# A change to a kernel

A Trainium2 kernel in raw Bass. Each change is traced through the code before it is run; then its result is given, and at the end why.

## The inputs

From the reference program:

~~~python
D_MODEL = 1024
BATCH = 1
SEQ = 256
DEPTH = 2
CONV_WIDTH = D_MODEL // 2
CONV_K = 3
N_HEADS = 8
QK_NOPE_DIM = 64
QK_ROPE_DIM = 32
V_HEAD_DIM = 64
QK_HEAD_DIM = QK_NOPE_DIM + QK_ROPE_DIM
Q_LORA_RANK = 256
KV_LORA_RANK = 128
ROPE_THETA = 10000.0
Q_BLOCK = 128
N_BRANCHES = 2
IN_COLS = 3 * CONV_WIDTH + Q_LORA_RANK + KV_LORA_RANK + QK_ROPE_DIM + N_BRANCHES * D_MODEL
N_EXPERTS = 16
N_GROUPS = 4
EXPERTS_PER_GROUP = N_EXPERTS // N_GROUPS
TOP_K = 2
D_EXPERT = 256
D_SHARED = 256
EPS = 1e-6
kernel_name = "hybrid_conv_mla_grouped_moe_adaln_encoder"
_drawn_inputs = setup_inputs
def setup_inputs(seed: int = 0) -> dict:
    key = jax.random.key(seed)
    ks = jax.random.split(key, 32)
    f32 = jnp.float32
    def nrm(k, shape, fan_in, mult=1.0):
        return jax.random.normal(k, shape, f32) * (mult * fan_in ** -0.5)
    def gain(k, shape):
        return 1.0 + 0.02 * jax.random.normal(k, shape, f32)
    x = jax.random.normal(ks[0], (BATCH, SEQ, D_MODEL), f32)
    c = jax.random.normal(ks[1], (BATCH, D_MODEL), f32)
    offset = jax.random.randint(ks[2], (BATCH, 1), 0, SEQ, dtype=jnp.int32)
    positions = jnp.broadcast_to(jnp.arange(SEQ, dtype=jnp.int32)[None, :], (BATCH, SEQ)) + offset
    L = DEPTH
    return {
        'x': x,
        'c': c,
        'positions': positions,
        'w_ada': nrm(ks[3], (L, D_MODEL, 6 * D_MODEL), D_MODEL, 0.5),
        'b_ada': 0.01 * jax.random.normal(ks[4], (L, 6 * D_MODEL), f32),
        'g_mix': gain(ks[5], (L, D_MODEL)),
        'g_ffn': gain(ks[6], (L, D_MODEL)),
        'w_in': nrm(ks[7], (L, D_MODEL, IN_COLS), D_MODEL),
        'conv_w': nrm(ks[8], (L, CONV_K, CONV_WIDTH), CONV_K),
        'g_q_a': gain(ks[9], (L, Q_LORA_RANK)),
        'w_uq': nrm(ks[10], (L, Q_LORA_RANK, N_HEADS * QK_HEAD_DIM), Q_LORA_RANK),
        'g_kv_a': gain(ks[11], (L, KV_LORA_RANK)),
        'w_ukv': nrm(ks[12], (L, KV_LORA_RANK, N_HEADS * (QK_NOPE_DIM + V_HEAD_DIM)), KV_LORA_RANK),
        'g_qn': gain(ks[13], (L, QK_HEAD_DIM)),
        'g_kn': gain(ks[14], (L, QK_HEAD_DIM)),
        'w_conv_out': nrm(ks[15], (L, CONV_WIDTH, D_MODEL), CONV_WIDTH),
        'w_attn_out': nrm(ks[16], (L, N_HEADS * V_HEAD_DIM, D_MODEL), N_HEADS * V_HEAD_DIM),
        'w_o': nrm(ks[17], (L, D_MODEL, D_MODEL), D_MODEL),
        'w_router': nrm(ks[18], (D_MODEL, N_EXPERTS), D_MODEL),
        'b_router': 0.01 * jax.random.normal(ks[19], (N_EXPERTS,), f32),
        'w_e_gate': nrm(ks[20], (L, N_EXPERTS, D_MODEL, D_EXPERT), D_MODEL),
        'w_e_up': nrm(ks[21], (L, N_EXPERTS, D_MODEL, D_EXPERT), D_MODEL),
        'w_e_down': nrm(ks[22], (L, N_EXPERTS, D_EXPERT, D_MODEL), D_EXPERT),
        'w_s_gate': nrm(ks[23], (L, D_MODEL, D_SHARED), D_MODEL),
        'w_s_up': nrm(ks[24], (L, D_MODEL, D_SHARED), D_MODEL),
        'w_s_down': nrm(ks[25], (L, D_SHARED, D_MODEL), D_SHARED),
    }
def setup_inputs(seed=0):
    import zlib
    import numpy as np
    out = dict(_drawn_inputs(seed))
    spreads = {}
    factors = {'g_q_a': 8.0, 'g_kv_a': 5.121, 'g_qn': 8.0, 'g_kn': 8.0}
    for name, (base, spread) in spreads.items():
        noise = np.random.default_rng([zlib.crc32(name.encode()), seed]).standard_normal(out[name].shape)
        drawn = base * np.exp(spread * noise) if base else spread * noise
        out[name] = __import__('jax').numpy.asarray(drawn.astype(out[name].dtype))
    for name, factor in factors.items():
        out[name] = (out[name] * factor).astype(out[name].dtype)
    return out
~~~

## The kernel

This version passes the check below. Parts that the changes do not touch are left out, as marked.

~~~python
from contextlib import ExitStack
import numpy as np
import concourse.bass as bass
from concourse import mybir
from concourse.alu_op_type import AluOpType as ALU
ACT = mybir.ActivationFunctionType
AX = mybir.AxisListType
F32 = mybir.dt.float32
BF16 = mybir.dt.bfloat16
I32 = mybir.dt.int32
F32R = mybir.dt.float32r
P = 128
EPS = 1e-6
ROPE_THETA = 10000.0
BANK = 512
SLOTS = 64
# ... lines 17 to 20 left out
    def __init__(self, sem, per_layer=1):
        self.sem, self.per_layer = sem, per_layer
    def __call__(self, layer, n=1):
        return self.sem, layer * self.per_layer + n
def trunk(nc, x, c, positions, w_ada, b_ada, g_mix, g_ffn, w_in, conv_w, g_q_a, w_uq, g_kv_a, w_ukv,
          g_qn, g_kn, w_conv_out, w_attn_out, w_o, w_router, b_router, w_e_gate, w_e_up, w_e_down,
          w_s_gate, w_s_up, w_s_down, out):
    _, S, D = x.shape
# ... lines 29 to 31 left out
    E, F = w_e_gate.shape[1], w_e_gate.shape[3]
    DH = g_qn.shape[1]
    NH = w_uq.shape[2] // DH
    VD = w_attn_out.shape[1] // NH
    ND = w_ukv.shape[2] // NH - VD
# ... lines 37 to 40 left out
    T = S // P
    C = D // P
    NB = CW // P
    LAT = QR + KR + RD
    QB = QR // P
    PAIRS = E // 2
    GROUPS = S // SLOTS
    EXTRAS = 8
    assert 2 * S // SLOTS <= EXTRAS
    STEPS = PAIRS + 1
    ITERS = EXTRAS // 2 - 1
# ... lines 52 to 57 stand in the diff
    o_lat = 3 * CW
    o_ga = o_lat + LAT
    o_gb = o_ga + D
    with ExitStack() as ctx:
        def sb(name, shape, dt=F32):
            return ctx.enter_context(nc.sbuf_tensor(name, shape, dt))
        def signal(name, per_layer=1):
            return Signal(ctx.enter_context(nc.semaphore(name)), per_layer)
        ring = sb("ring", [P, RING, CHUNK])
        w_lat = sb("w_lat", [P, QB * NH * DH + NH * (ND + VD)])
        uq_sb = w_lat[:, 0:QB * NH * DH].rearrange("p (k n) -> p k n", k=QB)
        ukv_sb = w_lat[:, QB * NH * DH:]
        sdown_sb = sb("sdown_sb", [P, FC, D])
        router_sb = sb("router_sb", [P, C, E])
        x_sb = sb("x_sb", [P, T, D])
        gate_rows = sb("gate_rows", [P, 2, D])
        ada_row = sb("ada_row", [P, BANK])
        ada_bias = sb("ada_bias", [P, 2, BANK])
        mod_cols = sb("mod_cols", [P, 2, 3, 2 * C])
        gain = sb("gain", [P, 2, 2, C])
# ... lines 78 to 110 left out
        slot_weight = sb("slot_weight", [P, PAIRS + 1])
# ... lines 112 to 125 left out
        def part(a, *shape):
            n = int(np.prod(shape))
            names = "abcd"[:len(shape)]
            v = work[:, a:a + n]
            if len(shape) == 1:
                return v
            return v.rearrange(f"p ({' '.join(names)}) -> p {' '.join(names)}",
                               **{k: s for k, s in zip(names, shape)})
        xn = part(0, T, D)
        merged = part(0, C, S)
        cc_tmp = part(2048, 2, BANK)
        u = part(3072, NB, S + 2)
        yc = part(4104, NB, S)
        qk = part(5128, T, 2, NH, DH)
        sq = part(8200, 2 * NH, DH)
        lat_n = part(8200, T, QR + KR)
        ada_acc = part(3072, 4 * BANK)
        v_sb = part(9736, T, NH, VD)
        qkT = part(10760, 2, 2, S)
        tanh_b = part(11784, C, S)
        oT = part(13832, NH // 2, S)
        probs = part(14856, 2, T, S)
        rot_tmp = part(14856, 4, 2 * NH, HALF)
        probsT = part(15880, 2, T, S)
        latT = part(15880, QB + 1, S)
        tanh_a = part(16904, 2, BANK)
        unused = part(16904, T, QR + KR)
        angle = part(11784, 3, T, 2, HALF)
        rows = part(13832, P)
        c_rows = part(14200, P)[0:C, :]
        ids_i = part(14000, SLOTS).bitcast(I32)
        count_i = part(14100, E + 1).bitcast(I32)
        onehot = over("onehot", work_address(2048), [P, T, E, SLOTS])
        weighted = part(4096, T, E, SLOTS)
        combT = over("combT", work_address(6144), [P, PAIRS, S])
        y = w_lat[:, 0:D]
        y_masked = w_lat[:, D:2 * D]
        y_high = over("y_high", work_address(2048), [P, D])
        y_low = over("y_low", work_address(2048 + D), [P, D])
        combT_weighted = w_lat[:, 0:PAIRS * S].rearrange("p (j s) -> p j s", j=PAIRS)
        hE = part(8192, C, E, SLOTS)
# ... lines 167 to 173 stand in the diff
        x_low = over("x_low", work_address(0), [P, T, D])
        x_high = over("x_high", hT_end - 4 * C * S, [P, T, D])
        listing = part(4096, 2048)
        NF = E * (GROUPS - 1)
        LEAD = 32
        flags = listing[:, 0:NF]
        run_sums = [listing[:, 64 + k * 96:64 + k * 96 + LEAD + NF] for k in range(2)]
        match = listing[:, 256:256 + EXTRAS * NF].rearrange("p (k e g) -> p k e g", k=EXTRAS, e=E)
        is_expert = listing[:, 640:640 + EXTRAS * E].rearrange("p (k e) -> p k e", k=EXTRAS)
# ... lines 183 to 189 left out
        psum = ctx.enter_context(nc.psum_tensor("psum", [P, 8, BANK], F32))
# ... lines 191 to 197 left out
        sdown_loaded = signal("sdown_loaded")
# ... lines 199 to 266 left out
        weighted_ready = signal("weighted_onehot_ready")
# ... lines 268 to 270 left out
        s_act_ready = signal("shared_act_ready")
        s_down_psum = signal("shared_down_issued")
        gather_psum = signal("gathered_in_psum", 2 * C)
        hE_act = signal("gathered_by_scalar", C)
        hE_dve = signal("gathered_by_vector", C)
        combT_psum = signal("weighted_turned", 4)
        weights_read = signal("slot_weights_ready", 4)
        combT_ready = signal("combT_ready", 4)
# ... lines 279 to 327 left out
        def ada_chunks(s, parts=range(4)):
            w = w_ada[s // 3, :, (s % 3) * 4 * BANK:(s % 3 + 1) * 4 * BANK].rearrange("(c p) n -> p c n", p=P)
# ... lines 330 to 339 left out
        for l in range(L):
# ... lines 341 to 345 left out
            in_chunk(l, "ga0", o_ga, BANK, unit_psum(l, 12))
            ada_chunks(3 * l + 1, [0])
            in_chunk(l, "ga1", o_ga + BANK, BANK, unit_psum(l, 14))
            ada_chunks(3 * l + 1, [1, 2])
            in_chunk(l, "gb0", o_gb, BANK, unit_psum(l, 16))
            ada_chunks(3 * l + 1, [3])
            in_chunk(l, "gb1", o_gb + BANK, BANK, unit_psum(l, 18))
# ... lines 353 to 355 left out
            for i in range(2):
                chunk((f"wo{i}", l), [(C, 0, 0, w_o[l, :, i * BANK:(i + 1) * BANK].rearrange("(c p) n -> p c n", p=P))],
# ... lines 358 to 362 left out
            for i in range(STEPS + 1):
                for part_no in range(2 if i < STEPS else 0):
                    chunk(("gu", l, i, part_no),
                          [(C, k * C // 2, at, expert_rows(w, l, i, k, part_no * D // 2, D // 2))
                           for k in range(2) for at, w in ((0, w_e_gate), (F, w_e_up))],
                          gu_psum(l, 2 * i + 1 + part_no))
                if i:
                    if i <= PAIRS:
                        pieces = [(2 * FC, 0, 0, w_e_down[l, 2 * i - 2:2 * i].rearrange("e (c p) n -> p (e c) n", p=P))]
                    else:
                        pieces = [(2 * FC, k * FC, 0, expert_rows(w_e_down, l, PAIRS, k, 0, F)) for k in range(2)]
# ... lines 374 to 391 left out
        sh_of = lambda l, which: mod_cols[:, l % 2, 0, 0:C] if which == 0 else mod_cols[:, l % 2, 1, C:2 * C]
        block = ctx.enter_context(nc.Block())
        @block.sync
        def _(sp):
# ... lines 396 to 398 left out
            def load_further_extras(l):
# ... lines 400 to 403 left out
                with sp.Fori(0, ITERS) as j:
                    with sp.If(listed > 2 * j + 2):
                        sp.wait_ge(*down_psum(l, 2 * STEPS))
                        for k in range(2):
# ... lines 408 to 413 left out
                            dst = slots[2].rearrange("p (k n) -> p k n", k=2 * FC)
                            sp.dma_start(dst[:, k * FC:(k + 1) * FC, :],
# ... lines 416 to 420 left out
            for n, (pieces, _) in enumerate(chunks):
# ... lines 422 to 439 left out
                for l in range(L):
# ... lines 441 to 445 left out
                    if n == number["shared", l]:
                        if l:
                            sp.wait_ge(*s_down_psum(l - 1))
                        sp.dma_start(sdown_sb[:, :, :], w_s_down[l].rearrange("(c p) n -> p c n", p=P)) \
                            .then_inc(sdown_loaded.sem, 16)
# ... lines 451 to 455 left out
        def _(gp):
# ... lines 457 to 465 left out
            gp.affine_select(out=tri[:, :], in_=tri[:, :], compare_op=ALU.is_gt, fill=0.0, base=0,
# ... lines 467 to 478 left out
            def gates(l, which):
# ... lines 480 to 483 left out
                for j in range(2):
                    q = 32 * (first + j)
                    ins = gp.partition_broadcast(gate_rows[:, which, j * BANK:(j + 1) * BANK], ada_row[q:q + 1, :], P)
# ... lines 487 to 499 left out
        def _(act):
            def load_bias(s):
                if s >= 2:
                    act.wait_ge(*ada_row_ready(0, s - 1))
                for j in range(4):
                    a = ((s % 3) * 4 + j) * BANK
                    act.dma_start(ada_bias[32 * j:32 * j + 32, s % 2, :],
                                  b_ada[s // 3, a:a + BANK].partition_broadcast(32)) \
# ... lines 508 to 528 left out
            def mod_columns(s, bank):
                act.wait_ge(*ada_turned(0, s + 1))
                src = psum[:, bank, :].rearrange("p (b j r) -> p j b r", b=4, r=32)[:, :, :, 0]
                nc.scalar.activation(mod_cols[:, (s // 3) % 2, s % 3, :].rearrange("p (j b) -> p j b", b=4), src,
                                     ACT.Identity).then_inc(mod_ready.sem, 1)
                if s + 2 < 3 * L:
                    load_bias(s + 2)
            def square_x(l, which):
                if which:
                    act.wait_ge(*mix_added(l))
                elif l:
# ... lines 540 to 542 left out
                for t in range(T):
                    ins = nc.scalar.activation(xn[:, t, :], x_sb[:, t, :], ACT.Square, accum_out=sumsq[:, t, 0:1])
                ins.then_inc(x_squares.sem, 1)
            def modulate_half(l, which):
                act.wait_ge(*gain_ready(l, which + 1))
                for b in range(2):
                    act.wait_ge(*xnT_ready(l, 4 * which + b + 1))
                    for k in range(2):
                        q = 2 * b + k
                        ins = nc.scalar.activation(hT[:, q, :], psum[:, 3 + b, k * S:(k + 1) * S], ACT.Identity,
                                                   bias=sh_of(l, which)[:, q:q + 1],
                                                   scale=gain[:, l % 2, which, q:q + 1])
# ... lines 555 to 560 left out
            for l in range(L):
# ... lines 562 to 564 left out
                for t in range(T):
                    act.wait_ge(*lat_psum(l, t + 1))
                    nc.scalar.activation(unused[:, t, 0:QR], psum[:, 2 + t, 0:QR], ACT.Square,
                                         accum_out=sumsq[:, t, 0:1])
                    nc.scalar.activation(unused[:, t, QR:], psum[:, 2 + t, QR:QR + KR], ACT.Square,
                                         accum_out=sumsq[:, t, 1:2]).then_inc(lat_squares.sem, 1)
                def copy_cc(j):
                    act.wait_ge(*unit_psum(l, 2 * j + 1))
                    nc.scalar.activation(cc_tmp[:, j, :], psum[:, 0, :], ACT.Identity).then_inc(cc_ready.sem, 1)
                copy_cc(0)
                for t in range(T):
                    act.wait_ge(*latT_psum(l, t + 1))
                    for b in range(QB + 1):
                        g = col("g_q_a", l, b) if b < QB else col("g_kv_a", l, 0)
                        ins = nc.scalar.activation(latT[:, b, t * P:(t + 1) * P], psum[:, 4 + t, b * P:(b + 1) * P],
                                                   ACT.Identity, scale=g)
                    ins.then_inc(latT_ready.sem, 1)
                copy_cc(1)
                for n, (t, what, bank) in enumerate(((0, "q", 2), (0, "kv", 4), (1, "q", 6), (1, "kv", 2))):
                    act.wait_ge(*up_psum(l, n + 1))
                    if what == "q":
                        flat = qk[:, t, 0].rearrange("p h d -> p (h d)")
                        nc.scalar.activation(flat[:, 0:BANK], psum[:, bank, :], ACT.Identity)
                        nc.scalar.activation(flat[:, BANK:], psum[:, bank + 1, 0:NH * DH - BANK], ACT.Identity) \
                            .then_inc(qkv_copied.sem, 1)
                    else:
                        src = psum[:, bank:bank + 2, :].rearrange("p b (h d) -> p (b h) d", d=ND + VD)
                        nc.scalar.activation(qk[:, t, 1, :, 0:ND], src[:, :, 0:ND], ACT.Identity)
                        nc.scalar.activation(v_sb[:, t, :, :], src[:, :, ND:], ACT.Identity) \
# ... lines 594 to 601 left out
                def copy_ya(j):
                    act.wait_ge(*unit_psum(l, 7 + j))
                    nc.scalar.activation(merged[:, 2 * j:2 * j + 2, :].rearrange("p c s -> p (c s)"),
                                         psum[:, j % 2, :], ACT.Identity, scale=0.5).then_inc(ya_ready.sem, 1)
# ... lines 606 to 624 left out
                def copy_qkT(h):
# ... lines 626 to 628 left out
                    nc.scalar.activation(qkT[0:DH, h % 2].rearrange("p a s -> p (a s)"), psum[0:DH, 2, :],
                                         ACT.Identity).then_inc(qkT_ready.sem, 1)
                copy_qkT(0)
                for h in range(NH):
# ... lines 633 to 637 left out
                    for t in range(T):
                        ins = nc.scalar.activation(probs[:, h % 2, t, :], psum[:, 4 + h % 2, t * S:(t + 1) * S], ACT.Exp,
                                                   bias=bias_m[:, h % 2, t:t + 1], scale=SCALE,
                                                   accum_out=denom[:, h % 2, t:t + 1])
# ... lines 642 to 649 left out
                    nc.scalar.activation(probsT[:, h % 2].rearrange("p a s -> p (a s)"), psum[:, 6, :],
                                         ACT.Identity).then_inc(pT_ready.sem, 1)
# ... lines 652 to 657 left out
                nc.scalar.activation(router_out[0:E, :], psum[0:E, 5, 0:S], ACT.Identity).then_inc(router_copied.sem, 1)
                act.wait_ge(*routerT_psum(l))
                nc.scalar.activation(r_small[:, 0, :], psum[:, 6, 0:T * E], ACT.Exp, scale=-1.0) \
                    .then_inc(router_exp.sem, 1)
                act.wait_ge(*s_gate_psum(l))
                nc.scalar.activation(s_tanh.rearrange("p c s -> p (c s)"), psum[:, 4, :], ACT.Tanh, scale=0.5) \
                    .then_inc(s_tanh_ready.sem, 1)
                act.wait_ge(*s_up_psum(l))
                act.wait_ge(*masked_ready(l))
                nc.scalar.activation(x_high[:, :, :], x_masked, ACT.Identity).then_inc(high_ready.sem, 1)
                for n in range(0, 2 * C, 2):
# ... lines 669 to 687 stand in the diff
                    nc.scalar.activation(y_high[:, :], y_masked, ACT.Identity).then_inc(y_high_ready.sem, 1)
                for i in range(STEPS + 1):
                    if i < STEPS:
# ... lines 691 to 696 stand in the diff
                            .then_inc(aT_ready.sem, 1)
                        if i in (4, 5):
                            act.wait_ge(*first_gathered(l, i - 3))
                            for m in range(C // 2):
                                q = (i - 4) * C // 2 + m
                                ins = nc.scalar.activation(hE[:, q, 0:2, :].rearrange("p e s -> p (e s)"),
                                                           psum[:, 7, m * P:(m + 1) * P], ACT.Identity,
                                                           bias=sh_of(l, 1)[:, q:q + 1],
                                                           scale=gain[:, l % 2, 1, q:q + 1])
                            ins.then_inc(first_tokens.sem, 1)
                        elif i == 6:
                            act.wait_ge(*first_turned(l))
                            nc.scalar.activation(combT_weighted_x, psum[:, 7, 0:S], ACT.Identity,
                                                 accum_out=slot_weight[:, PAIRS:]).then_inc(first_weights.sem, 1)
# ... lines 711 to 715 left out
                with act.Fori(0, ITERS) as j:
                    with act.If(listed > 2 * j + 2):
                        act.wait_ge(x_gathered.sem, j + before + 1)
                        for q in range(0, C, 2):
                            ins = nc.scalar.activation(hE[:, q, 0:2, :].rearrange("p e s -> p (e s)"),
                                                       psum[:, 4 + q % 2, (q // 2) * P:(q // 2 + 1) * P],
                                                       ACT.Identity, bias=sh_of(l, 1)[:, q:q + 1],
                                                       scale=gain[:, l % 2, 1, q:q + 1])
                        ins.then_inc(x_tokens_act.sem, 1)
                        act.wait_ge(x_turned.sem, j + before + 1)
                        nc.scalar.activation(combT_weighted_x, psum[:, 6, 0:S], ACT.Identity,
                                             accum_out=slot_weight[:, PAIRS:]).then_inc(x_weights.sem, 1)
# ... lines 728 to 731 left out
                        nc.scalar.activation(aT.rearrange("p c s -> p (c s)"), psum[:, 6, 0:FC * P],
                                             ACT.Identity).then_inc(x_aT.sem, 1)
                        act.wait_ge(x_down.sem, j + before + 1)
                        act.wait_ge(x_weights.sem, j + before + 1)
                        nc.scalar.activation(y[:, 0:BANK], psum[:, 4, :], ACT.Identity,
                                             scale=slot_weight[:, PAIRS:]).then_inc(x_y_act.sem, 1)
                        act.wait_ge(x_y_masked.sem, j + before + 1)
                        nc.scalar.activation(y_high[:, :], y_masked, ACT.Identity).then_inc(x_y_high.sem, 1)
        @block.vector
        def _(ve):
# ... lines 742 to 767 left out
            turn = 1.5 * 2.0 ** 23
# ... lines 769 to 774 left out
            link(nc.vector.tensor_scalar(angle[:, 2], angle[:, 1], turn, None, ALU.add))
            link(nc.vector.tensor_scalar(angle[:, 1], angle[:, 2], -turn, None, ALU.add))
# ... lines 777 to 783 left out
            def mean_squares(l, n, outs):
                for k, (dst, src, width) in enumerate(outs):
# ... lines 786 to 788 left out
            def norm_x(l, which):
                ve.wait_ge(*x_squares(l, which + 1))
                mean_squares(l, 5 if which else 1, [(mean_sq[:, 0:T], sumsq[:, :, 0], D)])
# ... lines 792 to 794 left out
            def add_bias(s, bank):
                ve.wait_ge(*(ada_in_psum(s // 3, s % 3) if s % 3 else ada_products_done(s // 3, 4)))
                ve.wait_ge(bias_loaded[s % 2].sem, 64 * (s // 2 + 1))
                if s:
# ... lines 799 to 801 left out
                    elif s % 3 == 2:
                        ve.wait_ge(*gate_ready(s // 3, 1))
                nc.vector.tensor_tensor(ada_row[:, :], psum[:, bank, :], ada_bias[:, s % 2, :], ALU.add) \
                    .then_inc(ada_row_ready.sem, 1)
            def gains(s):
# ... lines 807 to 809 left out
                nc.vector.scalar_tensor_tensor(out=gain[:, l % 2, which, :], in0=sc_of(l, which), scalar=1.0,
# ... lines 811 to 813 left out
            def modulate_half(l, which):
                for b in range(2, 4):
                    ve.wait_ge(*xnT_ready(l, 4 * which + b + 1))
                    for k in range(2):
                        q = 2 * b + k
                        ins = nc.vector.tensor_scalar(hT[:, q, :], psum[:, 3 + b, k * S:(k + 1) * S],
                                                      gain[:, l % 2, which, q:q + 1], sh_of(l, which)[:, q:q + 1],
# ... lines 821 to 828 left out
            for l in range(L):
# ... lines 830 to 911 left out
                for h in range(NH):
# ... lines 913 to 929 left out
                    elif h < 6:
# ... lines 931 to 950 left out
                def add_gated(which, sig, order, done, first=0):
                    ve.wait_ge(*gate_ready(l, which + 1))
                    for n, (t, half) in enumerate(order):
# ... lines 954 to 956 left out
                        xs = x_sb[:, t, half * BANK:(half + 1) * BANK]
                        link(nc.vector.tensor_tensor(tmp, psum[:, 2 * t + half, :],
                                                     gate_rows[:, which, half * BANK:(half + 1) * BANK], ALU.mult))
# ... lines 960 to 985 left out
                def first_ranks(values, groups, n, rank):
# ... lines 987 to 991 left out
                    nc.vector.tensor_tensor(a, vj, vi, ALU.is_gt)
# ... lines 993 to 1027 left out
                flat_act = s_act.rearrange("p c s -> p (c s)")
                link(nc.vector.scalar_tensor_tensor(out=flat_act, in0=s_tanh.rearrange("p c s -> p (c s)"), scalar=1.0,
                                                    in1=psum[:, 4, :], op0=ALU.add, op1=ALU.mult))
                nc.vector.scalar_tensor_tensor(out=flat_act, in0=flat_act, scalar=0.5, in1=psum[:, 5, :],
                                               op0=ALU.mult, op1=ALU.mult).then_inc(s_act_ready.sem, 1)
                ve.wait_ge(*onehot_ready(l))
                for t in range(T):
                    ins = nc.vector.tensor_tensor(weighted[:, t], onehot[:, t].bitcast(F32),
                                                  combine[:, t, :].unsqueeze(2).broadcast_to([P, E, SLOTS]), ALU.mult)
                ins.then_inc(weighted_ready.sem, 1)
                for n in range(1, 2 * C, 2):
# ... lines 1039 to 1050 stand in the diff
                    for k in range(2):
                        nc.vector.memset(run_sums[k][:, 0:LEAD], 0.0)
                    link(nc.vector.tensor_tensor(f3, lengths[:, :].unsqueeze(2).broadcast_to([P, E, GROUPS - 1]),
                                                 count_up[:, 1:GROUPS].unsqueeze(1).broadcast_to([P, E, GROUPS - 1]),
                                                 ALU.is_gt))
                    link(nc.vector.tensor_copy(run_sums[0][:, LEAD:], flags))
                    a, b, shift = run_sums[0], run_sums[1], 1
                    while shift < NF:
                        link(nc.vector.tensor_tensor(b[:, LEAD:], a[:, LEAD:], a[:, LEAD - shift:LEAD - shift + NF],
# ... lines 1060 to 1093 left out
                for i in range(STEPS + 1):
# ... lines 1095 to 1106 left out
                        ins.then_inc(first_weighted.sem, 1)
                    if i == 7:
                        ve.wait_ge(*first_weights(l))
                        nc.vector.tensor_scalar(combT[:, 0, :], combT_weighted_x, 0.0, None, ALU.is_gt) \
                            .then_inc(first_combT.sem, 1)
                    if i < STEPS:
                        ve.wait_ge(*tanh_ready(l, i + 1))
                        a = e_act[:, i % 2, :]
                        link(nc.vector.scalar_tensor_tensor(out=a, in0=e_tanh[:, i % 2, :], scalar=1.0,
# ... lines 1116 to 1121 stand in the diff
                        nc.vector.tensor_scalar(y[:, BANK:], psum[:, 6, :], slot_weight[:, i - 1:i], None, ALU.mult) \
                            .then_inc(y_dve.sem, 1)
                        ve.wait_ge(*y_dve(l, i))
                        ve.wait_ge(*y_act(l, i))
                        if i >= 2:
                            ve.wait_ge(*y_high_ready(l, i - 1))
                        nc.vector.tensor_scalar(y_masked.bitcast(I32), y.bitcast(I32), HIGH_BITS, None,
                                                ALU.bitwise_and).then_inc(y_masked_ready.sem, 1)
                        ve.wait_ge(*y_masked_ready(l, i))
# ... lines 1131 to 1134 left out
                with ve.Fori(0, ITERS) as j:
                    with ve.If(listed > 2 * j + 2):
# ... lines 1137 to 1148 left out
                        for q in range(1, C, 2):
                            ins = nc.vector.tensor_scalar(hE[:, q, 0:2, :].rearrange("p e s -> p (e s)"),
                                                          psum[:, 4 + q % 2, (q // 2) * P:(q // 2 + 1) * P],
                                                          gain[:, l % 2, 1, q:q + 1], sh_of(l, 1)[:, q:q + 1],
# ... lines 1153 to 1155 left out
                        nc.vector.tensor_scalar(combT[:, 0, :], combT_weighted_x, 0.0, None, ALU.is_gt) \
# ... lines 1157 to 1167 left out
                        nc.vector.tensor_scalar(y[:, BANK:], psum[:, 5, :], slot_weight[:, PAIRS:], None, ALU.mult) \
# ... lines 1169 to 1178 left out
        def _(pe):
            def turn(dst, src):
                return nc.tensor.transpose(dst, src, ident[0:src.shape[0], 0:src.shape[0]])
            def ada_products(s, bank):
                for i in range(4):
                    pe.wait_ge(*loaded(("ada", s, i)))
                    w = slot(("ada", s, i), 2)
                    for k in range(2):
                        q = 2 * i + k
                        for j in range(4):
                            ins = nc.tensor.matmul(psum[32 * j:32 * j + 32, bank, :], c_act[:, q, :],
                                                   w[:, k, j * BANK:(j + 1) * BANK], start=q == 0, stop=q == C - 1)
                    ins.then_inc(ada_products_done.sem, 1)
            def ada_reduce(s, bank):
                pe.wait_ge(*ada_scaled(s // 3, 4 * (s % 3)))
                for j in range(4):
                    ins = nc.tensor.matmul(psum[32 * j:32 * j + 32, bank, :], ones_f[:, :],
                                           ada_acc[:, j * BANK:(j + 1) * BANK], start=True, stop=True)
                ins.then_inc(ada_in_psum.sem, 1)
            def ada_turn(s, bank):
                pe.wait_ge(*ada_row_ready(0, s + 1))
                for b in range(4):
                    ins = turn(psum[:, bank, b * P:(b + 1) * P], ada_row[:, b * P:(b + 1) * P])
                ins.then_inc(ada_turned.sem, 1)
            def turn_x(l, which):
                pe.wait_ge(*xn_ready(l, which + 1))
                for b in range(4):
                    for k in range(2):
                        for t in range(T):
                            q = 2 * b + k
                            ins = turn(psum[:, 3 + b, k * S + t * P:k * S + (t + 1) * P], xn[:, t, q * P:(q + 1) * P])
# ... lines 1210 to 1237 left out
            turn(psum[:, 5, 0:C], c_rows).then_inc(c_psum.sem, 1)
# ... lines 1239 to 1241 left out
            turn(psum[:, 6, 0:NROWS], rows[0:NROWS, :]).then_inc(cols_psum.sem, 1)
            ada_turn(0, 7)
            for l in range(L):
# ... lines 1245 to 1259 left out
                for t in range(T):
                    pe.wait_ge(*lat_ready(l, t + 1))
                    for b in range(QB + 1):
                        ins = turn(psum[:, 4 + t, b * P:(b + 1) * P], lat_n[:, t, b * P:(b + 1) * P])
# ... lines 1264 to 1266 left out
                def up_q(t, bank):
                    for a, n in ((0, BANK), (BANK, NH * DH - BANK)):
                        for q in range(QB):
                            ins = nc.tensor.matmul(psum[:, bank + a // BANK, 0:n], latT[:, q, t * P:(t + 1) * P],
                                                   uq_sb[:, q, a:a + n], start=q == 0, stop=q == QB - 1)
                    ins.then_inc(up_psum.sem, 1)
                def up_kv(t, bank):
                    for a in range(2):
                        ins = nc.tensor.matmul(psum[:, bank + a, :], latT[:, QB, t * P:(t + 1) * P],
                                               ukv_sb[:, a * BANK:(a + 1) * BANK], start=True, stop=True)
# ... lines 1277 to 1294 left out
                def turn_qk(h):
                    if h:
                        pe.wait_ge(*qkT_ready(l, h))
                    for a in range(2):
                        for t in range(T):
                            ins = turn(psum[0:DH, 2, a * S + t * P:a * S + (t + 1) * P], qk[:, t, a, h, :])
                    ins.then_inc(qkT_psum.sem, 1)
                def turn_probs(h):
# ... lines 1303 to 1305 left out
                    for k in range(T):
                        for t in range(T):
                            ins = turn(psum[:, 6, k * S + t * P:k * S + (t + 1) * P],
# ... lines 1309 to 1323 left out
                for h in range(NH):
# ... lines 1325 to 1340 left out
                    elif h == 5:
# ... lines 1342 to 1352 left out
                for half in range(2):
                    if half:
                        ada_reduce(3 * l + 2, 4)
                    pe.wait_ge(*loaded((f"wo{half}", l)))
                    w = slot((f"wo{half}", l), C)
                    for t in range(T):
                        for q in range(C):
                            ins = nc.tensor.matmul(psum[:, 2 * t + half, :], merged[:, q, t * P:(t + 1) * P], w[:, q, :],
                                                   start=q == 0, stop=q == C - 1)
                        ins.then_inc(mix_psum.sem, 1)
                        if half and t == 0:
# ... lines 1364 to 1378 left out
                def shared_block(m, bank, sig=None):
                    for q in range(C):
                        ins = nc.tensor.matmul(psum[:, bank, (m % FC) * S:(m % FC + 1) * S], w[:, q, m * P:(m + 1) * P],
# ... lines 1382 to 1386 left out
                for t in range(T):
                    ins = turn(psum[:, 6, t * E:(t + 1) * E], router_out[0:E, t * P:(t + 1) * P])
                ins.then_inc(routerT_psum.sem, 1)
                shared_block(1, 4, s_gate_psum)
                shared_block(2, 5)
                pe.wait_ge(*chosen(l))
                if l + 1 < L:
                    pe.wait_ge(*mod_ready(0, 3 * l + 4))
                nc.tensor.matmul(psum[:, 7, 0:E], tri[:, :], sel_b[:, 0, :], start=True, stop=True)
                nc.tensor.matmul(psum[:, 7, E:2 * E], ones[:, :], sel_b[:, 0, :], start=True, stop=False)
                nc.tensor.matmul(psum[:, 7, E:2 * E], tri[:, :], sel_b[:, 1, :], start=False, stop=True)
                nc.tensor.matmul(psum[:, 7, 2 * E:3 * E], ones[:, :], sel_b[:, 0, :], start=True, stop=False)
# ... lines 1399 to 1445 stand in the diff
                        pe.wait_ge(*loaded(("gu", l, i, part_no)))
                        w = ring[:, number["gu", l, i, part_no] % RING, :].rearrange("p (k c n) -> p k c n", k=2, n=BANK)
                        for m in range(C // 2):
                            q = part_no * C // 2 + m
                            for k in range(2):
                                ins = nc.tensor.matmul(psum[k * SLOTS:(k + 1) * SLOTS, 4 + i % 2, :],
                                                       hE[:, q, (2 * i + k) % E, :], w[:, k, m, :], start=q == 0,
                                                       stop=q == C - 1)
                        ins.then_inc(gu_psum.sem, 1)
                def turn_act(i):
# ... lines 1456 to 1463 stand in the diff
                def down(i):
                    pe.wait_ge(*loaded(("down", l, i)))
                    pe.wait_ge(*aT_ready(l, i + 1))
# ... lines 1467 to 1474 stand in the diff
                        pe.wait_ge(*first_weights(l))
                    for half in range(2):
                        for q in range(FC):
                            for k in range(2):
                                ins = nc.tensor.matmul(psum[k * SLOTS:(k + 1) * SLOTS, 7 - half, :],
                                                       aT[:, q, k * SLOTS:(k + 1) * SLOTS],
                                                       w[:, k * FC + q, half * BANK:(half + 1) * BANK],
                                                       start=q == 0, stop=q == FC - 1)
                        ins.then_inc(down_psum.sem, 1)
                def add_tokens(i):
                    pe.wait_ge(*combT_ready(l, 4))
# ... lines 1486 to 1489 left out
                    for t in range(T):
                        for half in range(2):
                            for part_y in (y_high, y_low):
                                ins = nc.tensor.matmul(psum[:, 2 * t + half, :], combT[:, i % PAIRS, t * P:(t + 1) * P],
                                                       part_y[:, half * BANK:(half + 1) * BANK], start=False,
                                                       stop=i == STEPS - 1 and part_y is y_low)
                    ins.then_inc(added_psum.sem, 1)
                def first_extras(i):
                    pe.wait_ge(*y_act(l, i - 1))
                    if i < 6:
                        pe.wait_ge(*first_onehot(l))
                        for m in range(C // 2):
                            q = (i - 4) * C // 2 + m
                            for t in range(T):
                                for part_x in (x_high, x_low):
                                    ins = nc.tensor.matmul(psum[:, 7, m * P:(m + 1) * P],
                                                           part_x[:, t, q * P:(q + 1) * P],
                                                           onehot_x[:, t].rearrange("p e s -> p (e s)"),
                                                           start=t == 0 and part_x is x_high,
                                                           stop=t == T - 1 and part_x is x_low)
                        ins.then_inc(first_gathered.sem, 1)
                    else:
                        pe.wait_ge(*first_weighted(l))
                        for t in range(T):
                            ins = turn(psum[:, 7, t * P:(t + 1) * P], weighted_x[:, t].rearrange("p e s -> p (e s)"))
                        ins.then_inc(first_turned.sem, 1)
# ... lines 1516 to 1521 stand in the diff
                        add_tokens(i - 2)
                    if i in (4, 5, 6):
                        first_extras(i)
                    if 1 <= i <= STEPS:
                        down(i - 1)
                pe.wait_ge(*extras_ready(l))
                listed = pe.value_load(n_extras[0:1, 0:1], min_val=0, max_val=EXTRAS)
                before = pe.value_load(passes_before[0:1, 0:1], min_val=0, max_val=L * ITERS)
                first = number["down", l, PAIRS] - 2
                with pe.Fori(0, ITERS) as j:
                    with pe.If(listed > 2 * j + 2):
                        pe.wait_ge(x_onehot.sem, j + before + 1)
                        for q in range(C):
                            for t in range(T):
                                for part_x in (x_high, x_low):
                                    ins = nc.tensor.matmul(psum[:, 4 + q % 2, (q // 2) * P:(q // 2 + 1) * P],
                                                           part_x[:, t, q * P:(q + 1) * P],
                                                           onehot_x[:, t].rearrange("p e s -> p (e s)"),
                                                           start=t == 0 and part_x is x_high,
                                                           stop=t == T - 1 and part_x is x_low)
                        ins.then_inc(x_gathered.sem, 1)
                        pe.wait_ge(x_weighted.sem, j + before + 1)
                        for t in range(T):
                            ins = turn(psum[:, 6, t * P:(t + 1) * P], weighted_x[:, t].rearrange("p e s -> p (e s)"))
# ... lines 1546 to 1556 left out
                        for q in range(FC):
                            ins = turn(psum[:, 6, q * P:(q + 1) * P], e_act[:, 0, q * P:(q + 1) * P])
                        ins.then_inc(x_aT_psum.sem, 1)
                        pe.wait_ge(x_aT.sem, j + before + 1)
                        w = ring[:, (first + 2) % RING, :].rearrange("p (k n) -> p k n", k=2 * FC)
                        for half in range(2):
                            for q in range(FC):
                                for k in range(2):
                                    ins = nc.tensor.matmul(psum[k * SLOTS:(k + 1) * SLOTS, 4 + half, :],
                                                           aT[:, q, k * SLOTS:(k + 1) * SLOTS],
                                                           w[:, k * FC + q, half * BANK:(half + 1) * BANK],
                                                           start=q == 0, stop=q == FC - 1)
# ... lines 1569 to 1572 left out
                        for t in range(T):
                            for half in range(2):
                                for part_y in (y_high, y_low):
                                    ins = nc.tensor.matmul(psum[:, 2 * t + half, :], combT[:, 0, t * P:(t + 1) * P],
                                                           part_y[:, half * BANK:(half + 1) * BANK], start=False,
                                                           stop=True, skip_group_check=True)
                        ins.then_inc(x_free.sem, 1)
                turn(psum[:, 4, 0:P], ident[:, :]).then_inc(moe_psum.sem, 1)
# ... lines 1581 to 1597 left out
~~~

## The check

Each version is built for the chip and then run in the instruction-level simulator with its race detector on. The run must end, and the outputs must be finite and agree with the reference within bounds. A version can fail by a data race, a semaphore race, a deadlock, NaN or inf, wrong values, a read of memory that it has not written, or a refusal by the build. The simulator fills memory that was never written with NaN and refuses most reads of bytes that still belong to an earlier tile. The race detector takes semaphore waits and drains, with what follows from them, as order. Queue order serves between TensorE's matmuls and transposes, except in the row-tile case below; on another engine it does not order a compute instruction's write after an earlier compute instruction's read, whatever the distance. It also counts as data races, when nothing orders them, two engines on one PSUM bank and 32-partition quadrant, reads included; two matmuls from different row tiles of one tiling mode into one bank and quadrant; and two Pool instructions in which different Q7 cores both read or both write the same 16 partitions, the cores being counted from each operand's start partition. A wait on an engine's compute instruction covers its earlier compute instructions. Most reads of SBUF or PSUM bytes last written under another tensor's name are refused, padding included.

## Change 1, to the kernel above

~~~diff
--- before.py
+++ after.py
@@ -52,6 +52,7 @@
     SCALE = DH ** -0.5
     FC = F // P
     UNITS = 22
+    TURN_BANKS = (5, 6, 7, 5)
     F_LOADED = 6 * 16
     assert (S, D, CW, QR, KR, F, E, NH, DH, VD) == (256, 1024, 512, 256, 128, 256, 16, 8, 96, 64)
     o_cb, o_cc, o_cx = 0, CW, 2 * CW
@@ -167,7 +168,7 @@
         e_tanh = part(16384, 2, F)
         e_act = part(16896, 2, F)
         s_tanh = part(16384, FC, S)
-        s_act = part(16896, FC, S)
+        s_act = w_lat[:, 2 * D:2 * D + FC * S].rearrange("p (c s) -> p c s", c=FC)
         aT = part(17408, FC, P)
         router_out = part(17664, S)
         x_masked = part(8192, T, D)
@@ -669,19 +670,23 @@
                     half, q = divmod(n, C)
                     act.wait_ge(*gather_psum(l, n + 1))
                     nc.scalar.activation(hE[:, q, half * 8:half * 8 + 8, :].rearrange("p e s -> p (e s)"),
-                                         psum[:, 4 + n % 4, :], ACT.Identity, bias=sh_of(l, 1)[:, q:q + 1],
+                                         psum[:, 4 + (n + 2) % 4, :], ACT.Identity, bias=sh_of(l, 1)[:, q:q + 1],
                                          scale=gain[:, l % 2, 1, q:q + 1]).then_inc(hE_act.sem, 1)
-                for b in range(4):
-                    act.wait_ge(*combT_psum(l, b + 1))
-                    for k in range(2):
-                        ins = nc.scalar.activation(combT_weighted[:, 2 * b + k, :], psum[:, 4 + b, k * S:(k + 1) * S],
-                                                   ACT.Identity, accum_out=slot_weight[:, 2 * b + k:2 * b + k + 1])
-                    ins.then_inc(weights_read.sem, 1)
-                act.wait_ge(*weights_read(l, 4))
+                def read_turned():
+                    for b, bank in enumerate(TURN_BANKS):
+                        act.wait_ge(*combT_psum(l, b + 1))
+                        for k in range(2):
+                            ins = nc.scalar.activation(combT_weighted[:, 2 * b + k, :],
+                                                       psum[:, bank, k * S:(k + 1) * S], ACT.Identity,
+                                                       accum_out=slot_weight[:, 2 * b + k:2 * b + k + 1])
+                        ins.then_inc(weights_read.sem, 1)
+                    act.wait_ge(*weights_read(l, 4))
                 def weight_y(i):
                     act.wait_ge(*down_psum(l, 2 * i + 1))
                     if i:
                         act.wait_ge(*y_low_ready(l, i))
+                    else:
+                        act.wait_ge(*combT_ready(l, 4))
                     nc.scalar.activation(y[:, 0:BANK], psum[:, 7, :], ACT.Identity, scale=slot_weight[:, i:i + 1]) \
                         .then_inc(y_act.sem, 1)
                     act.wait_ge(*y_masked_ready(l, i + 1))
@@ -691,6 +696,8 @@
                         act.wait_ge(*gu_psum(l, 2 * i + 2))
                         nc.scalar.activation(e_tanh[:, i % 2, :], psum[:, 4 + i % 2, 0:F], ACT.Tanh, scale=0.5) \
                             .then_inc(tanh_ready.sem, 1)
+                    if i == 0:
+                        read_turned()
                     if i >= 1:
                         act.wait_ge(*aT_psum(l, i))
                         nc.scalar.activation(aT.rearrange("p c s -> p (c s)"), psum[:, 6, 0:FC * P], ACT.Identity) \
@@ -1039,12 +1046,8 @@
                     half, q = divmod(n, C)
                     ve.wait_ge(*gather_psum(l, n + 1))
                     nc.vector.tensor_scalar(hE[:, q, half * 8:half * 8 + 8, :].rearrange("p e s -> p (e s)"),
-                                            psum[:, 4 + n % 4, :], gain[:, l % 2, 1, q:q + 1],
+                                            psum[:, 4 + (n + 2) % 4, :], gain[:, l % 2, 1, q:q + 1],
                                             sh_of(l, 1)[:, q:q + 1], ALU.mult, ALU.add).then_inc(hE_dve.sem, 1)
-                for b in range(4):
-                    ve.wait_ge(*weights_read(l, b + 1))
-                    nc.vector.tensor_scalar(combT[:, 2 * b:2 * b + 2, :], combT_weighted[:, 2 * b:2 * b + 2, :], 0.0, None,
-                                            ALU.is_gt).then_inc(combT_ready.sem, 1)
                 def list_extras():
                     f3 = flags.rearrange("p (e g) -> p e g", e=E)
                     link(nc.vector.tensor_scalar(lengths[:, :], lengths[:, :], 1.0 / SLOTS, None, ALU.mult))
@@ -1116,6 +1119,11 @@
                                                             in1=psum[:, 4 + i % 2, 0:F], op0=ALU.add, op1=ALU.mult))
                         nc.vector.scalar_tensor_tensor(out=a, in0=a, scalar=0.5, in1=psum[:, 4 + i % 2, F:2 * F],
                                                        op0=ALU.mult, op1=ALU.mult).then_inc(act_ready.sem, 1)
+                    if i == 0:
+                        for b in range(4):
+                            ve.wait_ge(*weights_read(l, b + 1))
+                            nc.vector.tensor_scalar(combT[:, 2 * b:2 * b + 2, :], combT_weighted[:, 2 * b:2 * b + 2, :],
+                                                    0.0, None, ALU.is_gt).then_inc(combT_ready.sem, 1)
                     if i >= 1:
                         ve.wait_ge(*down_psum(l, 2 * i))
                         ve.wait_ge(*weights_read(l, 4))
@@ -1399,47 +1407,53 @@
                 nc.tensor.matmul(psum[:, 7, 2 * E:3 * E], ones[:, :], sel_b[:, 1, :], start=False, stop=True) \
                     .then_inc(rank_psum.sem, 1)
                 shared_block(3, 5, s_up_psum)
-                pe.wait_ge(*s_act_ready(l))
-                pe.wait_ge(sdown_loaded.sem, 16 * (l + 1))
-                for t in range(T):
-                    for half in range(2):
-                        for q in range(FC):
-                            ins = nc.tensor.matmul(psum[:, 2 * t + half, :], s_act[:, q, t * P:(t + 1) * P],
-                                                   sdown_sb[:, q, half * BANK:(half + 1) * BANK],
-                                                   start=q == 0, stop=False)
-                ins.then_inc(s_down_psum.sem, 1)
                 pe.wait_ge(*onehot_ready(l))
                 pe.wait_ge(*ranks_read(l))
                 pe.wait_ge(*high_ready(l))
                 pe.wait_ge(*low_ready(l))
                 for n in range(2 * C):
                     half, q = divmod(n, C)
+                    if n == 2:
+                        pe.wait_ge(*s_act_ready(l))
                     if n >= 4:
                         pe.wait_ge(*(hE_act if n % 2 == 0 else hE_dve)(l, (n - 4) // 2 + 1))
                     for t in range(T):
                         for part_x in (x_high, x_low):
-                            ins = nc.tensor.matmul(psum[:, 4 + n % 4, :], part_x[:, t, q * P:(q + 1) * P],
+                            ins = nc.tensor.matmul(psum[:, 4 + (n + 2) % 4, :], part_x[:, t, q * P:(q + 1) * P],
                                                    onehot[:, t, half * 8:half * 8 + 8, :]
                                                    .rearrange("p e s -> p (e s)"),
                                                    start=t == 0 and part_x is x_high,
                                                    stop=t == T - 1 and part_x is x_low)
                     ins.then_inc(gather_psum.sem, 1)
-                pe.wait_ge(*weighted_ready(l))
-                for b in range(4):
-                    pe.wait_ge(*(hE_act if b % 2 == 0 else hE_dve)(l, (2 * C - 4 + b) // 2 + 1))
-                    for k in range(2):
-                        for t in range(T):
-                            j = 2 * b + k
-                            ins = turn(psum[:, 4 + b, k * S + t * P:k * S + (t + 1) * P],
-                                       weighted[:, t, 2 * j:2 * j + 2, :].rearrange("p e s -> p (e s)"))
-                    ins.then_inc(combT_psum.sem, 1)
-                def turned_read(b):
-                    pe.wait_ge(*weights_read(l, b + 1))
+                def shared_down():
+                    pe.wait_ge(*s_act_ready(l))
+                    pe.wait_ge(sdown_loaded.sem, 16 * (l + 1))
+                    for t in range(T):
+                        for half in range(2):
+                            for q in range(FC):
+                                ins = nc.tensor.matmul(psum[:, 2 * t + half, :], s_act[:, q, t * P:(t + 1) * P],
+                                                       sdown_sb[:, q, half * BANK:(half + 1) * BANK],
+                                                       start=q == 0, stop=False)
+                    ins.then_inc(s_down_psum.sem, 1)
+                def turn_weighted():
+                    pe.wait_ge(*weighted_ready(l))
+                    for b, bank in enumerate(TURN_BANKS):
+                        if b == 3:
+                            pe.wait_ge(*weights_read(l, 1))
+                        for k in range(2):
+                            for t in range(T):
+                                j = 2 * b + k
+                                ins = turn(psum[:, bank, k * S + t * P:k * S + (t + 1) * P],
+                                           weighted[:, t, 2 * j:2 * j + 2, :].rearrange("p e s -> p (e s)"))
+                        ins.then_inc(combT_psum.sem, 1)
                 def gate_up(i):
                     if i >= 2:
                         pe.wait_ge(*act_ready(l, i - 1))
+                    elif i == 0:
+                        pe.wait_ge(*hE_act(l, C))
+                        pe.wait_ge(*hE_dve(l, C))
                     else:
-                        turned_read(i)
+                        pe.wait_ge(*weights_read(l, 4))
                     if i == PAIRS:
                         pe.wait_ge(*first_tokens(l, 2))
                     for part_no in range(2):
@@ -1456,8 +1470,6 @@
                     pe.wait_ge(*act_ready(l, i + 1))
                     if i:
                         pe.wait_ge(*y_dve(l, i))
-                    else:
-                        turned_read(2)
                     for q in range(FC):
                         ins = turn(psum[:, 6, q * P:(q + 1) * P], e_act[:, i % 2, q * P:(q + 1) * P])
                     ins.then_inc(aT_psum.sem, 1)
@@ -1467,8 +1479,6 @@
                     w = slot(("down", l, i), 2 * FC)
                     if i:
                         pe.wait_ge(*y_act(l, i))
-                    else:
-                        turned_read(3)
                     if i in (3, 4):
                         pe.wait_ge(*first_tokens(l, i - 2))
                     elif i == 5:
@@ -1516,6 +1526,10 @@
                 for i in range(STEPS + 2):
                     if i < STEPS:
                         gate_up(i)
+                    if i == 0:
+                        turn_weighted()
+                    if i == 1:
+                        shared_down()
                     if 1 <= i <= STEPS:
                         turn_act(i - 1)
                     if i >= 2:
~~~

### Trace

**Step 1. Hunks in order.**
- Constants: `TURN_BANKS = (5, 6, 7, 5)` is added.
- Views: `s_act` moves from `part(16896, FC, S)` to `w_lat[:, 2 * D:2 * D + FC * S]`.
- ACT: the gather bank becomes `4 + (n + 2) % 4`. The reads of the turned weights become `read_turned()`, using the new banks. `weight_y(0)` gains a wait on `combT_ready(l, 4)`. `read_turned()` is called at i == 0, after the tanh.
- Vector: the same gather bank change. The `combT` loop moves into trip i == 0, after `act_ready`.
- TensorE: the shared down product becomes `shared_down()`, called at i == 1. `s_act_ready` is waited at n == 2. The turns become `turn_weighted()`, called after `gate_up(0)`. `gate_up(0)` waits `hE_act`/`hE_dve` at C, and `gate_up(1)` waits `weights_read(l, 4)`. `turned_read` and its calls in `turn_act` and `down` go.

**Step 2. Is the new `s_act` in bounds and disjoint?** `w_lat` has 2·8·96 + 8·128 = 1536 + 1024 = 2560 words. The view is 2048 to 2560, which ends exactly at the edge. `combT_weighted` is 0 to 8·256 = 2048, `y` 0 to 1024, `y_masked` 1024 to 2048, so all stay clear of it. It is a view of `w_lat` itself, so no second tensor name arises. `flat_act` is written by Vector before its second instruction and TensorE read it. The first of those is inside `link`, which serves the read-after-write.

**Step 3. Who else touches words 2048 to 2560?** `ukv_sb` covers 1536 to 2560 and is read by `up_kv`. Vector writes `s_act` after TensorE's shared blocks, which are later in that queue. The reload for the next layer must follow TensorE's reads in `shared_down()`. The load's waits are left out. The same load also overwrites `y_masked` (1024 to 2048), which is live until the last step. Vector reaches that only after `down_psum`, and every `down` follows `shared_down()` on TensorE, so a wait that protects `y_masked` also covers `s_act`. The place of `combT_weighted_x` is left out; its first write waits `first_turned` from trip 6, after `shared_down()`.

**Step 4. Gather banks.** n = 0, 1, 2, 3 go to banks 6, 7, 4, 5; n = 4 to bank 6 again; n = 12 to 15 to banks 6, 7, 4, 5. Both readers use the same expression.
- Bank 6 at n = 0 held the router turn. ACT reads it for `router_exp`, and ACT's later `high_ready` is awaited first.
- Bank 7 at n = 1 held the ranks, and `ranks_read` is awaited.
- Banks 4 and 5 are read by Vector for `s_act`, and `if n == 2: pe.wait_ge(*s_act_ready(l))` stands before n = 2 and 3.
- At n = 4 the wait is `hE_act` ≥ 1, the read of n = 0 in the same bank. At n = 15 it is `hE_dve` ≥ 6, the sixth odd gather, n = 11, bank 5. The counts match.

**Step 5. `gate_up(0)` and the turns.** `gate_up(0)` writes bank 4, last read for n = 14 by ACT. `hE_act(l, C)` and `hE_dve(l, C)` are 8 each, so all sixteen reads are done. The same waits free banks 5, 6 and 7 for b = 0, 1, 2. For b = 3, bank 5 again, `weights_read(l, 1)` means ACT has read both halves of b = 0. `combT_psum` still rises four times a layer.

**Step 6. The waits that went with `turned_read`.** `gate_up(1)` writes bank 5 after `weights_read(l, 4)`, so ACT's b = 3 read is over. `turn_act(0)` writes bank 6 and `down(0)` banks 7 and 6, both later on TensorE than that same wait. `down(0)` also waits `aT_ready(l, 1)`, so ACT's copy of bank 6 is finished. `gate_up(2)` reuses bank 4 after `act_ready(l, 1)`: Vector's reads of it, and behind `tanh_ready` ACT's read. No bank conflict in trips 0 to 2; later trips keep their former waits.

**Step 7. Can the engines wait in a ring?** TensorE: `gate_up(0)`, turns 0 to 2, wait `weights_read` 1. ACT: waits `gu_psum` 2, tanh, waits `combT_psum` 1, reads, increments. Nothing loops back. Vector in trip 0 needs `tanh_ready` 1, then `weights_read` 1 to 4. TensorE's `gate_up(1)` needs `weights_read` 4, from ACT alone. ACT's trip 1 needs `gu_psum` 4, then `aT_psum` 1, for which TensorE needs `act_ready` 1, issued by Vector before its new waits. `weight_y(0)` needs `down_psum` 1 and `combT_ready` 4. All are reached. The releasing signal of the shared-weights chunk is left out; `s_up_psum` closes its last read.

**Step 8. Does anything overwrite `combT_weighted` while Vector still reads it?** Formerly the `combT` loop preceded `act_ready` 1, so `down_psum` covered it. Now it follows `act_ready` 1, and that chain is lost. ACT's write of `y[:, 0:BANK]` is closed by the new `act.wait_ge(*combT_ready(l, 4))`. Vector's own write of `y[:, BANK:]`, words 512 to 1024, is the sharper case: the b = 1 instruction read exactly those words, queue order is no order here, and neither `down_psum(l, 2)` nor `weights_read(l, 4)` follows `combT_ready`.

**Step 9. Another order for that write.** In trip 1, before the write, Vector issues `link(nc.vector.scalar_tensor_tensor(out=a, ...))`, and the next instruction takes `in0=a`. `link`'s body is left out, but that read-after-write needs its wait: the Trainium skill's Vector page says the pipeline drain does not make a same-engine read safe. That wait is on a Vector instruction behind all four `combT` instructions, so it covers their reads. The write of `y` stands after it, and `y_masked` later still. Closed by the `link` in trip 1.

**Step 10. `weighted` and `listing`.** Both are words 4096 to 6144. `list_extras` overwrites `weighted`, which TensorE now reads during trip 0. Its call is left out. Any call from trip 1 on follows Vector's `weights_read(l, 4)`, hence all turns; a call before that would race. `first_onehot` is first wanted at i == 4, so a later call is possible; the printed lines do not settle it.

**Step 11. `shared_down()` and accumulation.** Banks 0 to 3 were read by `add_gated` on Vector, ahead of `s_act_ready`. The group starts at i == 1 with `start=q == 0`, and `add_tokens(0)` adds with `start=False` at i == 2, so the start still comes first. `sdown_sb` is reloaded for the next layer behind `s_down_psum(l - 1)`, which is still incremented once per layer, with its data reads ended.

**Step 12. Weighing.** The riskiest access is Vector's write of `y[:, BANK:]` over `combT_weighted`; the `link` in trip 1 orders it, and `combT_ready` orders ACT's half. The residual doubt is the unseen place of `list_extras()`, which would give a data race. On the printed lines the banks, counts and values agree, so the version is expected to pass.

Verdict before the run: it passes the check (chance of passing: 83 in 100).

### Result

The version passed the check.

## Why change 1 passed

A near version failed with a data race:

~~~text
RaceCondition: Single-core race (core 0)
WRITE(w_lat) without proper synchronization with prior op READ(w_lat) which is DVE instruction #233, but this WRITE is only synchronized with DVE instructions through #232.
Prior Instruction I-1870 : DVE TensorScalarPtr wait:S[slot_weights_ready]>=1 out=[dt.float32r@combT_set:[[2048, 128], [1, 512]]] in=[dt.float32@w_lat_set:[[2560, 128], [1, 512]], 0] op0=AluOpType.is_gt reverse0=False op1=AluOpType.bypass reverse1=False apply_transpose=False is_tensor_scalar_addr=False is_scalar_tensor_tensor=False is_tensor_tensor_scan=False negate_second_output=False  update:S[combT_ready]++1
[cut]
~~~

From that version to this one:

~~~diff
--- before.py
+++ after.py
@@ -686,4 +686,6 @@
                     if i:
                         act.wait_ge(*y_low_ready(l, i))
+                    else:
+                        act.wait_ge(*combT_ready(l, 4))
                     nc.scalar.activation(y[:, 0:BANK], psum[:, 7, :], ACT.Identity, scale=slot_weight[:, i:i + 1]) \
                         .then_inc(y_act.sem, 1)
~~~

The change moves the four `combT` instructions behind Vector's `act_ready` increment of trip 0. Before it they stood ahead of that increment, so the chain `act_ready`, `aT_psum`, `aT_ready`, `down_psum` carried them to ACT. Now `act.wait_ge(*down_psum(l, 2 * i + 1))` at i = 0 no longer shows that Vector has read `combT_weighted`, although `y` lies in the same words of `w_lat`.

The line that keeps it right is `act.wait_ge(*combT_ready(l, 4))` in `weight_y(0)`: four increments a layer, so all four reads have ended.

The near version lacks only that wait. Its message names the prior read: DVE I-1870, waiting `slot_weights_ready` >= 1, 512 words from offset 0 of `w_lat`, which is the b = 0 instruction and DVE #233. The write was ordered only through #232. The writer is cut off; likely it is ACT's `y[:, 0:BANK]`, words 0 to 512, which covers exactly those words.

The deciding rule comes from the check and the message: a write on one engine needs a semaphore path from another engine's earlier read of the same bytes, and `down_psum` gave a path that ends one instruction short. The engines being unsynchronized without semaphores is also what the Trainium skill's architecture page states.

On a chip. No chip run of this version is shown, and a pass in the simulator leaves that open.

The trace in hindsight. The forecast was right, and by the real cause. Step 8 decided it: the chain through `act_ready` 1 is lost, and `combT_ready` closes ACT's write of `y`. The near version's message bears out the loss for words 0 to 512.



Step 9 rested on the left-out body of `link` for Vector's own write of `y[:, BANK:]`; the pass shows that write ordered in the simulator, without showing by which line. Step 10 left open where `list_extras()` is called; the pass settles that no race over `weighted` was found there. Step 3 leaned on unseen reload waits and step 7 on the unseen release of the shared-weights chunk; neither failed.

To carry over. When reads are moved behind the increment that used to cover them, find each later write to those bytes, through every view of the buffer, and check that it waits on a signal raised after the moved reads.
